# A change to a kernel

A Trainium2 kernel in Tile for eight cores. Each change is traced through the code before it is run; then its result is given, and at the end why.

## The inputs

From the reference program:

~~~python
D_MODEL = 2048
BATCH = 1
SEQ = 512
DEPTH = 2
N_MIXERS = 2
N_FOX = (DEPTH + 1) // 2
N_RWKV = DEPTH // 2
FOX_HEAD_DIM = 64
FOX_HEADS = D_MODEL // FOX_HEAD_DIM
Q_BLOCK = 128
RWKV_HEAD_DIM = 64
RWKV_HEADS = D_MODEL // RWKV_HEAD_DIM
DECAY_LORA = max(32, int(round(1.8 * math.sqrt(D_MODEL) / 32)) * 32)
ICLR_LORA = max(32, int(round(1.8 * math.sqrt(D_MODEL) / 32)) * 32)
VRES_LORA = max(32, int(round(1.3 * math.sqrt(D_MODEL) / 32)) * 32)
N_SHIFT_MIX = 6
NORM_EPS = 1e-6
LNX_EPS = 64e-5
kernel_name = "fox_rwkv7_interleaved_adaln_trunk"
_drawn_inputs = setup_float32
def setup_float32(seed: int = 0) -> dict:
    key = jax.random.key(0)
    ks = iter(jax.random.split(key, 40))
    D, H = D_MODEL, FOX_HEADS
    def nrm(shape, scale):
        return jax.random.normal(next(ks), shape, jnp.float32) * scale
    def uni(shape, lo, hi):
        return jax.random.uniform(next(ks), shape, jnp.float32, minval=lo, maxval=hi)
    return {
        "x": nrm((BATCH, SEQ, D), 1.0),
        "c": nrm((BATCH, D), 1.0),
        "norm_w": 1.0 + nrm((DEPTH, D), 0.02),
        "w_mod": nrm((DEPTH, D, 3 * D), D ** -0.5),
        "b_mod": nrm((DEPTH, 3 * D), 0.02),
        "fox_w_in": nrm((N_FOX, D, 4 * D + H), D ** -0.5),
        "fox_b_f": uni((N_FOX, H), 1.0, 4.0),
        "fox_q_norm_w": 1.0 + nrm((N_FOX, FOX_HEAD_DIM), 0.02),
        "fox_k_norm_w": 1.0 + nrm((N_FOX, FOX_HEAD_DIM), 0.02),
        "fox_w_out": nrm((N_FOX, D, D), D ** -0.5),
        "rwkv_mu": uni((N_RWKV, N_SHIFT_MIX, D), 0.0, 1.0),
        "rwkv_w_in": nrm((N_RWKV, 4, D, D), D ** -0.5),
        "rwkv_w0": uni((N_RWKV, D), -6.0, -1.0),
        "rwkv_w1": nrm((N_RWKV, D, DECAY_LORA), D ** -0.5),
        "rwkv_w2": nrm((N_RWKV, DECAY_LORA, D), 0.5 * DECAY_LORA ** -0.5),
        "rwkv_a0": nrm((N_RWKV, D), 0.1),
        "rwkv_a1": nrm((N_RWKV, D, ICLR_LORA), D ** -0.5),
        "rwkv_a2": nrm((N_RWKV, ICLR_LORA, D), 0.5 * ICLR_LORA ** -0.5),
        "rwkv_v0": nrm((N_RWKV, D), 0.1),
        "rwkv_v1": nrm((N_RWKV, D, VRES_LORA), D ** -0.5),
        "rwkv_v2": nrm((N_RWKV, VRES_LORA, D), 0.5 * VRES_LORA ** -0.5),
        "rwkv_k_k": 0.85 + nrm((N_RWKV, D), 0.02),
        "rwkv_k_a": 1.0 + nrm((N_RWKV, D), 0.02),
        "rwkv_r_k": nrm((N_RWKV, RWKV_HEADS, RWKV_HEAD_DIM), 0.1),
        "rwkv_lnx_w": 1.0 + nrm((N_RWKV, D), 0.02),
        "rwkv_lnx_b": nrm((N_RWKV, D), 0.02),
        "rwkv_w_out": nrm((N_RWKV, D, D), D ** -0.5),
    }
def setup_float32(seed=0):
    import zlib
    import numpy as np
    out = dict(_drawn_inputs(seed))
    spreads = {}
    factors = {'norm_w': 3.114,
     'fox_q_norm_w': 8.0,
     'fox_k_norm_w': 8.0,
     'rwkv_a0': 3.169,
     'rwkv_v0': 2.924,
     'rwkv_lnx_w': 40.631,
     'rwkv_lnx_b': 39.123,
     'rwkv_k_k': 4.902,
     'rwkv_k_a': 2.676}
    for name, (base, spread) in spreads.items():
        noise = np.random.default_rng([zlib.crc32(name.encode()), seed]).standard_normal(out[name].shape)
        drawn = base * np.exp(spread * noise) if base else spread * noise
        out[name] = __import__('jax').numpy.asarray(drawn.astype(out[name].dtype))
    for name, factor in factors.items():
        out[name] = (out[name] * factor).astype(out[name].dtype)
    return out
def setup_inputs():
    return {k: jnp.asarray(v).astype(jnp.bfloat16) for k, v in setup_float32(0).items()}
~~~

## The kernel

This version passes the check below. Parts that the changes do not touch are left out, as marked.

~~~python
import math
import numpy as np
import ml_dtypes
from concourse import mybir
import concourse.bass as bass
BF = mybir.dt.bfloat16
F32 = mybir.dt.float32
F16 = mybir.dt.float16
ALU = mybir.AluOpType
ACT = mybir.ActivationFunctionType
AX = mybir.AxisListType
RG = [list(range(8))]
C8 = ("core_a", "core_b", "hbm")
LNEXP = "natural_log_exp_and_others"
def input_shard_spec():
    s1 = (None, C8)
    return {
        "rwkv_mu": (None, None, C8),
        "rwkv_w_in": (None, None, None, C8),
        "rwkv_w1": (None, C8, None),
        "rwkv_a1": (None, C8, None),
        "rwkv_v1": (None, C8, None),
# ... lines 23 to 32 left out
def _const_table():
# ... lines 34 to 39 left out
    def add(name, a):
        nonlocal n
        a = np.broadcast_to(np.asarray(a, np.float32), (128, a.shape[1]))
        off[name] = (n, n + a.shape[1])
        cols.append(a)
        n += a.shape[1]
    add("id", (p == j) * 1.0)
# ... lines 47 to 56 left out
    for h in range(4):
        add("sel%d" % h, ((p % 32 == h) & (p < 96)) * np.ones((1, 128)))
    return np.concatenate(cols, axis=1).astype(ml_dtypes.bfloat16), off
def kernel(tc, ins, outs):
    nc = tc.nc
    V, A, G, T = nc.vector, nc.scalar, nc.gpsimd, nc.tensor
    tab_np, off = _const_table()
    NT = tab_np.shape[1]
    tab = nc.inline_tensor(tab_np, name="const_tab")
    out = outs[0][0]
    def exchange(dst, src, pattern, kind):
        with tc.collective(replica_groups=RG, shared_outs=[dst], sems=1) as cc:
            (r,) = cc.sems
            inc = cc.remote_dma_broadcast_einops(dst, src, remote_sem=r, **{kind: pattern})
            cc.wait_inc(r, inc, acquire=[dst])
    from contextlib import ExitStack
    with tc.sbuf_pool(name="k", bufs=1) as kp, tc.sbuf_pool(name="w", bufs=1) as wp, \
            tc.sbuf_pool(name="fox", bufs=2) as fx, tc.psum_pool(name="ps", bufs=1) as pp:
        es = ExitStack()
        ea = es.enter_context(tc.sbuf_pool(name="early", bufs=2, reuse_waits="tile"))
        def big(shape, dt=BF):
            return fx.tile(shape, dt, name="bigt", tag="A", bufs=6)
        def ps(X, shape=(128, 512), dt=F32, tag="w"):
            return pp.tile(list(shape), dt, name="pst", tag=tag + X, bufs={"w": 3, "y": 1}[tag])
# ... lines 81 to 83 left out
        rc = kp.tile([16, 128], BF, name="rc")
        ld(out=rc[:], in_=ch(ins["c"][0]))
        ctab = kp.tile([128, NT], BF, name="ctab")
        cb = lambda n: ctab[:, off[n][0]:off[n][1]]
        ld(out=ctab[:, 0:128], in_=tab[:, 0:128])
        rb = kp.tile([20, 128], BF, name="rb")
# ... lines 90 to 98 left out
        ld(out=rb[0:16, :], in_=ch(ins["norm_w"][0]))
        xs = [big([128, 2, 2048]) for _ in range(2)]
        xsrc = lambda t: ins["x"][0][t * 128:(t + 1) * 128, :]
        for t in range(2):
            ld(out=xs[0][:, t, :], in_=xsrc(t))
        rr = kp.tile([38, 128], BF, name="rr")
        rq = kp.tile([2, 128], BF, name="rq")
        idb = cb("id")
        idf = kp.tile([128, 128], F32, name="idf")
        V.tensor_copy(out=idf[:], in_=idb)
        idh = kp.tile([128, 128], F16, name="idh")
        V.tensor_scalar(out=idh[:], in0=idb, scalar1=1.0, scalar2=None, op0=ALU.mult)
        ones = kp.tile([128, 128], BF, name="ones")
        G.memset(ones[:], 1.0)
        zeroc = kp.tile([128, 1], F32, name="zeroc")
        G.memset(zeroc[:], 0.0)
        eps_t = kp.tile([128, 1], F32, name="eps_t")
        V.memset(eps_t[:], 1e-6)
        lxe = kp.tile([128, 1], F32, name="lxe")
        V.memset(lxe[:], 64e-5)
        lnb = kp.tile([128, 1], F32, name="lnb")
        V.memset(lnb[:], 0.5 * math.log(2.0 ** 20))
        col = kp.tile([128, 76], F32, name="col")
        def cols(src, n, a):
            p = ps("B", (128, n), BF)
            T.transpose(p[:], src[:], idb[0:n, 0:n])
            V.tensor_copy(out=col[:, a:a + n], in_=p[:])
        cols(rc, 16, 0)
        th = kp.tile([128, 16], F32, name="thc")
        cact = kp.tile([128, 16], F16, name="cact")
        V.tensor_scalar(out=th[:], in0=col[:, 0:16], scalar1=-80.0, scalar2=None, op0=ALU.max)
        A.activation(out=th[:], in_=th[:], func=ACT.Exp, scale=-1.0)
        V.tensor_scalar(out=th[:], in0=th[:], scalar1=1.0, scalar2=None, op0=ALU.add)
        V.reciprocal(out=th[:], in_=th[:])
        V.tensor_tensor(out=cact[:], in0=th[:], in1=col[:, 0:16], op=ALU.mult)
        cols(rb, 20, 16)
        pm = ps("A", (128, 4))
        for b in range(4):
            for k in range(16):
                T.matmul(pm[:, b:b + 1], lhsT=wm0[k // 8][:, k % 8, b * 128:(b + 1) * 128], rhs=cact[:, k:k + 1], start=(k == 0), stop=(k == 15))
        mod0 = kp.tile([128, 4], F32, name="mod0")
        V.tensor_tensor(out=mod0[:], in0=pm[:], in1=col[:, 32:36], op=ALU.add)
        mall = kp.tile([128, 8, 4], F32, name="mall")
        exchange(mall[:], mod0[:], "R p f -> S p R f", "repeat")
        g0 = kp.tile([128, 8, 2], F32, name="g0")
        G.tensor_scalar(out=g0[:], in0=mall[:, :, 2:4], scalar1=1.0, scalar2=None, op0=ALU.add)
        G.tensor_tensor(out=g0[:], in0=g0[:], in1=col[:, 16:32].rearrange("p (r b) -> p r b", b=2), op=ALU.mult)
        V.tensor_copy(out=xs[1][0:1, 0, 0:1], in_=mod0[0:1, 0:1])
        V.tensor_copy(out=xs[1][0:1, 1, 0:1], in_=mod0[0:1, 0:1])
        for t in range(2):
            ld(out=xs[1][:, t, :], in_=xsrc(2 + t))
        fwv = ins["fox_w_in"][0].rearrange("(k p) n -> p k n", p=128)
        fw = []
        for j in range(2):
            fw.append(big([128, 16, 256]))
            if j == 0:
                V.tensor_copy(out=fw[0][0:1, 0, 0:1], in_=mod0[0:1, 0:1])
                V.tensor_copy(out=fw[0][0:1, 8, 0:1], in_=mod0[0:1, 0:1])
            if j == 1:
                ld(out=ctab[:, 128:NT], in_=tab[:, 128:NT])
                for i, n in enumerate(("fox_q_norm_w", "fox_k_norm_w")):
                    for r in range(2):
                        ld(out=rq[i:i + 1, r * 64:r * 64 + 64], in_=ins[n][0:1, :])
                ld(out=rr[10:22, :], in_=ins["rwkv_mu"][0].rearrange("i (k p) -> (i k) p", p=128))
            for half in range(2):
                ld(out=fw[j][:, half * 8:half * 8 + 8, :], in_=fwv[:, half * 8:half * 8 + 8, bass.ds(pid * 256 + j * 2048, 256)])
        wf = ea.tile([128, 16, 4], BF, name="wf", bufs=1)
        ld(out=wf[:], in_=fwv[:, :, bass.ds(pid * 4 + 8192, 4)])
        bft = kp.tile([1, 4], BF, name="bft")
        ld(out=bft[:], in_=ins["fox_b_f"][0:1, :])
        for j in range(2, 4):
            fw.append(big([128, 16, 256]))
            ld(out=fw[j][:], in_=fwv[:, :, bass.ds(pid * 256 + j * 2048, 256)])
        wmr = []
        for l, m in ((0, 2), (1, 0), (1, 1), (1, 2)):
            d = big([128, 16, 256])
            ld(out=d[:], in_=wmv[l][:, :, bass.ds(pid * 256 + m * 2048, 256)])
            wmr.append(d)
        xo = ea.tile([128, 4, 256], BF, name="xo", bufs=1)
        ld(out=xo[:], in_=ins["x"][0].rearrange("(t p) d -> p t d", p=128)[:, :, bass.ds(pid * 256, 256)])
        wout0 = fx.tile([128, 16, 256], BF, name="wout0", bufs=1)
        ld(out=wout0[:], in_=ins["fox_w_out"][0].rearrange("(k p) n -> p k n", p=128))
        l1w = wp.tile([128, 2, 256], BF, name="l1w")
        for n, o, w in (("rwkv_w1", 0, 96), ("rwkv_a1", 96, 96), ("rwkv_v1", 192, 64)):
            ld(out=l1w[:, :, o:o + w], in_=ins[n][0].rearrange("(k p) n -> p k n", p=128))
        l2w = wp.tile([96, 3, 256], BF, name="l2w")
        for i, (n, w) in enumerate((("rwkv_w2", 96), ("rwkv_a2", 96), ("rwkv_v2", 64))):
            ld(out=l2w[0:w, i, :], in_=ins[n][0])
        for i, (l, m) in enumerate(((0, 2), (1, 0), (1, 1), (1, 2))):
            ld(out=rr[2 * i:2 * i + 2, :], in_=ch(ins["b_mod"][l][bass.ds(pid * 256 + m * 2048, 256)]))
        ld(out=rr[8:10, :], in_=ch(ins["norm_w"][1][bass.ds(pid * 256, 256)]))
        for i, n in enumerate(("rwkv_w0", "rwkv_a0", "rwkv_v0", "rwkv_k_k", "rwkv_k_a", "rwkv_r_k", "rwkv_lnx_w", "rwkv_lnx_b")):
            src = ins[n][0]
            if n == "rwkv_r_k":
                src = src.rearrange("h n -> (h n)")
            ld(out=rr[22 + 2 * i:24 + 2 * i, :], in_=ch(src))
        rwv = ins["rwkv_w_in"][0].rearrange("j (k p) n -> j p k n", p=128)
        rw = {j: wp.tile([128, 16, 256], BF, name="rw%d" % j) for j in range(4)}
        wout1 = wp.tile([128, 16, 256], BF, name="wout1")
        def late_loads(gate):
            for j in (1, 2, 0, 3):
                V.tensor_copy(out=rw[j][0:1, 0, 0:1], in_=gate)
            V.tensor_copy(out=wout1[0:1, 0, 0:1], in_=gate)
            for j in (1, 2, 0, 3):
                ld(out=rw[j][:], in_=rwv[j])
            ld(out=wout1[:], in_=ins["rwkv_w_out"][0].rearrange("(k p) n -> p k n", p=128))
        def rstd(dst, src, n, nm):
            t1 = kp.tile([128, n], F32, name=nm + "a")
            A.activation(out=t1[:], in_=src, func=ACT.Ln, scale=1.0 / 2048, bias=eps_t[:])
            A.activation(out=dst, in_=t1[:], func=ACT.Exp, scale=-0.5)
        hT = ea.tile([128, 16, 512], F16, name="hT", bufs=1)
        junk = ea.tile([128, 1024], BF, name="junk", bufs=1)
        junk2 = ea.tile([128, 1024], BF, name="junk2", bufs=1)
        for hf in range(2):
            ssq = kp.tile([128, 2, 2], F32, name="ssq%d" % hf)
            dg = ea.tile([128, 2, 128], F16, name="dg")
            for t in range(2):
                A.activation(out=junk[:], in_=xs[hf][:, t, 0:1024], func=ACT.Square, accum_out=ssq[:, t, 0:1])
                V.scalar_tensor_tensor(out=junk2[:], in0=xs[hf][:, t, 1024:2048], scalar=1.0, in1=xs[hf][:, t, 1024:2048], op0=ALU.mult, op1=ALU.mult, accum_out=ssq[:, t, 1:2])
            sst = kp.tile([128, 2], F32, name="sst%d" % hf)
            V.tensor_tensor(out=sst[:], in0=ssq[:, :, 0], in1=ssq[:, :, 1], op=ALU.add)
            rx = kp.tile([128, 2], F32, name="rx%d" % hf)
            rstd(rx[:], sst[:], 2, "rx%d" % hf)
            for t in range(2):
                V.tensor_scalar(out=dg[:, t, :], in0=idb, scalar1=rx[:, t:t + 1], scalar2=None, op0=ALU.mult)
            for k2 in range(8):
                pt = ps("AB"[k2 % 2], (128, 2, 256))
                for kk in range(2):
                    k = k2 * 2 + kk
                    for t in range(2):
                        T.matmul(pt[:, kk, t * 128:(t + 1) * 128], lhsT=xs[hf][:, t, k * 128:(k + 1) * 128], rhs=dg[:, t, :], start=True, stop=True, skip_group_check=True)
                for kk in range(2):
                    k = k2 * 2 + kk
                    o = hT[:, k, hf * 256:(hf + 1) * 256]
                    if k2 % 2 == 0:
                        A.activation(out=o, in_=pt[:, kk, :], func=ACT.Identity, scale=g0[:, k // 2, k % 2:k % 2 + 1], bias=mall[:, k // 2, k % 2:k % 2 + 1])
                    else:
                        V.tensor_scalar(out=o, in0=pt[:, kk, :], scalar1=g0[:, k // 2, k % 2:k % 2 + 1], scalar2=mall[:, k // 2, k % 2:k % 2 + 1], op0=ALU.mult, op1=ALU.add)
        cols(rq, 2, 74)
        def proj(X, lhs, rhs, m=128, tag="w"):
            p = ps(X, tag=tag)
            for k in range(16):
                T.matmul(p[0:m, :], lhsT=lhs(k), rhs=rhs(k), start=(k == 0), stop=(k == 15))
            return p
        qk = {}
        for j, nm in ((0, "q"), (1, "k")):
            dst = fx.tile([128, 2, 512], F16, name="qk" + nm, bufs=1)
            qk[nm] = dst
            wcol = kp.tile([128, 1], F32, name="wc" + nm)
            V.tensor_scalar(out=wcol[:], in0=col[:, 74 + j:75 + j], scalar1=(0.125 if nm == "q" else 1.0), scalar2=None, op0=ALU.mult)
            for b in range(2):
                p = proj("A", lambda k: fw[j][:, k, b * 128:(b + 1) * 128], lambda k: hT[:, k, :])
                sq = ea.tile([128, 512], BF, name="sq")
                A.activation(out=sq[:], in_=p[:], func=ACT.Square)
                pn = ps("B")
                T.matmul(pn[:], lhsT=cb("blk"), rhs=sq[:], start=True, stop=True)
                ln = ea.tile([128, 512], F32, name="ln")
                A.activation(out=ln[:], in_=pn[:], func=ACT.Ln, scale=1.0 / 64, bias=eps_t[:])
                rs = ea.tile([128, 512], F32, name="rs")
                A.activation(out=rs[:], in_=ln[:], func=ACT.Exp, scale=-0.5)
                V.scalar_tensor_tensor(out=dst[:, b, :], in0=p[:], scalar=wcol[:], in1=rs[:], op0=ALU.mult, op1=ALU.mult)
        wf3 = ea.tile([128, 16, 68], BF, name="wf3", bufs=1)
        G.memset(wf3[:], 0.0)
        for i in range(3):
            G.tensor_copy(out=wf3[:, :, i * 32:i * 32 + 4], in_=wf[:])
        pf = proj("A", lambda k: wf3[:, k, :], lambda k: hT[:, k, :], 68)
        pb = ps("B", (128, 1))
        b3 = kp.tile([1, 68], BF, name="b3")
        G.memset(b3[:], 0.0)
        for i in range(3):
            G.tensor_copy(out=b3[0:1, i * 32:i * 32 + 4], in_=bft[:])
        T.matmul(pb[0:68, :], lhsT=b3[:], rhs=ones[0:1, 0:1], start=True, stop=True)
        bf_c = kp.tile([128, 1], F32, name="bf_c")
        V.tensor_copy(out=bf_c[0:68, :], in_=pb[0:68, :])
        fab = ea.tile([68, 512], F32, name="fab", bufs=1)
        fmn = ea.tile([68, 512], F32, name="fmn", bufs=1)
        A.activation(out=fab[:], in_=pf[0:68, :], func=ACT.Abs, bias=bf_c[0:68, :])
        A.activation(out=fab[:], in_=fab[:], func=ACT.Exp, scale=-1.0)
        A.activation(out=fab[:], in_=fab[:], func=ACT.Ln, bias=1.0)
        V.tensor_scalar(out=fmn[:], in0=pf[0:68, :], scalar1=bf_c[0:68, :], scalar2=0.0, op0=ALU.add, op1=ALU.min)
        cum = ea.tile([68, 512], F32, name="cum", bufs=1)
        V.tensor_tensor_scan(out=cum[:], data0=fmn[:], data1=fab[:], initial=0.0, op0=ALU.add, op1=ALU.subtract)
        chi = ea.tile([68, 512], BF, name="chi", bufs=1)
        cmd = ea.tile([68, 512], BF, name="cmd", bufs=1)
        cr = fx.tile([68, 512], BF, name="cr", bufs=1)
        V.tensor_scalar(out=chi[:], in0=cum[:], scalar1=-1.0, scalar2=None, op0=ALU.mult)
        V.scalar_tensor_tensor(out=fmn[:], in0=cum[:], scalar=-1.0, in1=chi[:], op0=ALU.mult, op1=ALU.subtract)
        V.tensor_copy(out=cmd[:], in_=fmn[:])
        V.tensor_copy(out=cr[0:32, :], in_=chi[0:32, :])
        V.tensor_copy(out=cr[32:64, :], in_=cmd[32:64, :])
        V.tensor_tensor(out=cr[64:68, :], in0=fmn[64:68, :], in1=cmd[64:68, :], op=ALU.subtract)
        vT = kp.tile([128, 2, 512], BF, name="vT")
        vtok = fx.tile([128, 4, 256], BF, name="vtok", bufs=1)
        for b in range(2):
            p = proj("A", lambda k: fw[2][:, k, b * 128:(b + 1) * 128], lambda k: hT[:, k, :])
            A.activation(out=vT[:, b, :], in_=p[:], func=ACT.Copy)
            pt = ps("B", (128, 4, 128), BF)
            for t in range(4):
                T.transpose(pt[:, t, :], vT[:, b, t * 128:(t + 1) * 128], idb)
            V.tensor_copy(out=vtok[:, :, b * 128:(b + 1) * 128], in_=pt[:])
        ogs, oall, pos = [], [], []
        zs = fx.tile([128, 2, 512], BF, name="zs", bufs=1)
        def sigmoid(zc):
            A.activation(out=zc, in_=zc, func=ACT.Exp, scale=-1.0)
            A.activation(out=zc, in_=zc, func=ACT.Ln, bias=1.0)
            A.activation(out=zc, in_=zc, func=ACT.Exp, scale=-1.0)
        def zfox(hf):
            p = ps("B", (128, 2, 256), tag="y")
            for b in range(2):
                for k in range(16):
                    T.matmul(p[:, b, :], lhsT=fw[3][:, k, b * 128:(b + 1) * 128], rhs=hT[:, k, hf * 256:(hf + 1) * 256], start=(k == 0), stop=(k == 15), skip_group_check=True)
                    if k % 4 == 3:
                        yield
            tz = ea.tile([128, 2, 256], F32, name="ln")
            V.tensor_scalar(out=tz[:], in0=p[:], scalar1=-80.0, scalar2=None, op0=ALU.max)
            sigmoid(tz[:])
            V.tensor_tensor(out=zs[:, :, hf * 256:(hf + 1) * 256], in0=tz[:], in1=p[:], op=ALU.mult)
            yield
        units = [(0, [0, 2]), (0, [1, 3]), (1, [0, 2]), (1, [1, 3])] + [(i, [h]) for i in (2, 3) for h in range(4)]
        def score(u):
            i, hs = units[u]
            n, nk = len(hs), (i + 1) * 128
            s = ps("A", (128, n, nk))
            for j, h in enumerate(hs):
                b, hp = h // 2, h % 2
                P = slice(hp * 64, hp * 64 + 64)
                T.matmul(s[:, j, :], lhsT=cb("sel%d" % h)[0:68, :], rhs=cr[:, 0:nk], start=True, stop=False, skip_group_check=True)
                T.matmul(s[:, j, nk - 128:nk], lhsT=idb, rhs=cb("caus"), start=False, stop=False, skip_group_check=True)
                T.matmul(s[:, j, :], lhsT=qk["q"][P, b, i * 128:(i + 1) * 128], rhs=qk["k"][P, b, 0:nk], start=False, stop=True, skip_group_check=True)
            nm = fx.tile([128, n], F32, name="nm", bufs=3)
            V.tensor_reduce(out=nm[:], in_=s[:], axis=AX.X, op=ALU.max, negate=True)
            return s, nm
        def expo(u, s, nm):
            i, hs = units[u]
            n, nk = len(hs), (i + 1) * 128
            pr = fx.tile([128, n, nk], F16, name="pr", bufs=3)
            rsum = fx.tile([128, n], F32, name="rsum", bufs=3)
            for j in range(n):
                A.activation(out=pr[:, j, :], in_=s[:, j, :], func=ACT.Exp, bias=nm[:, j:j + 1], accum_out=rsum[:, j:j + 1])
            return pr, rsum
        def diag(u, rsum):
            n = len(units[u][1])
            ri = fx.tile([128, n], F32, name="ri", bufs=3)
            V.reciprocal(out=ri[:], in_=rsum[:])
            dgi = fx.tile([128, n, 128], F16, name="dgi", bufs=2)
            for j in range(n):
                V.tensor_scalar(out=dgi[:, j, :], in0=idh[:], scalar1=ri[:, j:j + 1], scalar2=None, op0=ALU.mult)
            return dgi
        def trans(u, pr, dgi):
            i, hs = units[u]
            n, nk = len(hs), (i + 1) * 128
            pt = ps("A", (128, n, nk))
            for j in range(n):
                for kb in range(i + 1):
                    T.matmul(pt[:, j, kb * 128:(kb + 1) * 128], lhsT=pr[:, j, kb * 128:(kb + 1) * 128], rhs=dgi[:, j, :], start=True, stop=True, skip_group_check=True)
            return pt
        def evac(u, pt):
            i, hs = units[u]
            n, nk = len(hs), (i + 1) * 128
            pT = fx.tile([128, n, nk], F16, name="pT", bufs=2)
            if u % 3 != 2:
                A.activation(out=pT[:], in_=pt[:], func=ACT.Copy)
            else:
                V.tensor_copy(out=pT[:], in_=pt[:])
            return pT
        def pvmm(u, pT):
            i, hs = units[u]
            if i % 2 == 0 and hs[0] == 0:
                pos.append(ps("A", (128, 2, 256), tag="y"))
            for j, h in enumerate(hs):
                b, hp = h // 2, h % 2
                P = slice(hp * 64, hp * 64 + 64)
                for kb in range(i + 1):
                    T.matmul(pos[-1][P, b, (i % 2) * 128:(i % 2) * 128 + 128], lhsT=vtok[:, kb, h * 64:(h + 1) * 64], rhs=pT[:, j, kb * 128:(kb + 1) * 128], start=(kb == 0), stop=(kb == i), skip_group_check=True)
        def finish_og(hf):
            og = fx.tile([128, 2, 256], BF, name="og", bufs=2)
            V.tensor_tensor(out=og[:], in0=pos[-1][:], in1=zs[:, :, hf * 256:(hf + 1) * 256], op=ALU.mult)
            oa = big([128, 8, 2, 256])
            exchange(oa[:], og[:], "R p b t -> S p R b t", "repeat")
            oall.append(oa)
            return og
        def attention():
            ex = expo(0, *score(0))
            pT = None
            for u in range(len(units)):
                nx = score(u + 1) if u + 1 < len(units) else None
                yield
                if u > 0:
                    pvmm(u - 1, pT)
                if u == 4:
                    yield "half"
                dgi = diag(u, ex[1])
                pt = trans(u, ex[0], dgi)
                ex = expo(u + 1, *nx) if nx else None
                pT = evac(u, pt)
            pvmm(len(units) - 1, pT)
            yield "half"
        def run(*gens):
            gens = list(gens)
            while gens:
                for g in list(gens):
                    try:
                        next(g)
                    except StopIteration:
                        gens.remove(g)
        modr = kp.tile([128, 8], F32, name="modr")
        g1 = kp.tile([128, 2], F32, name="g1")
        grow = kp.tile([128, 256], F32, name="grow")
        xoT = fx.tile([128, 2, 512], BF, name="xoT", bufs=1)
        ka = kp.tile([128, 4], F32, name="ka")
        def modrest():
            cols(rr, 38, 36)
            V.tensor_copy(out=ka[:, 0:2], in_=col[:, 66:68])
            V.tensor_scalar(out=ka[:, 2:4], in0=col[:, 66:68], scalar1=-1.0, scalar2=1.0, op0=ALU.mult, op1=ALU.add)
            for b in range(2):
                pt = ps("B", (128, 4, 128), BF)
                for t in range(4):
                    T.transpose(pt[:, t, :], xo[:, t, b * 128:(b + 1) * 128], idb)
                A.activation(out=xoT[:, b, :], in_=pt[:].rearrange("p t c -> p (t c)"), func=ACT.Copy)
                yield
            prm = ps("B", (128, 8))
            for b in range(8):
                for k in range(16):
                    T.matmul(prm[:, b:b + 1], lhsT=wmr[b // 2][:, k, (b % 2) * 128:(b % 2) * 128 + 128], rhs=cact[:, k:k + 1], start=(k == 0), stop=(k == 15))
                    if k == 15:
                        yield
            V.tensor_tensor(out=modr[:], in0=prm[:], in1=col[:, 36:44], op=ALU.add)
            V.scalar_tensor_tensor(out=g1[:], in0=modr[:, 4:6], scalar=1.0, in1=col[:, 44:46], op0=ALU.add, op1=ALU.mult)
            yield
            pg = ps("B", (128, 256))
            for b in range(2):
                T.matmul(pg[:, b * 128:(b + 1) * 128], lhsT=modr[:, 6 + b:7 + b].broadcast_to([128, 128]), rhs=idf[:], start=True, stop=True)
            A.activation(out=grow[:], in_=pg[:], func=ACT.Copy)
            yield
        man = tc.manual_schedule(engines={mybir.EngineType.PE, mybir.EngineType.Activation, mybir.EngineType.DVE})
        man.__enter__()
        ga = attention()
        zg = zfox(0)
        while True:
            r = next(ga)
            for _ in range(3):
                next(zg, None)
            if r == "half":
                break
        run(zg)
        og0 = finish_og(0)
        fill = [modrest(), zfox(1)]
        for n in range(4):
            next(ga)
            for _ in range(6):
                if fill and next(fill[0], "end") == "end":
                    fill.pop(0)
            if n == 0:
                late_loads(og0[0:1, 0, 0:1])
# ... lines 453 to 460 left out
        HP = [slice(0, 64), slice(64, 128)]
        hlast = kp.tile([128, 2, 2], F16, name="hlast")
        V.memset(hlast[:], 0.0)
        S = kp.tile([128, 2, 64], F32, name="S")
        V.memset(S[:], 0.0)
        Sb0 = kp.tile([128, 2, 64], BF, name="Sb0")
        V.memset(Sb0[:], 0.0)
        state = {"Sb": Sb0}
        def f32t():
            return wk.tile([128, 2, 256], F32, name="f32t", bufs=4)
        def b16t():
            return wk.tile([128, 2, 256], BF, name="b16t", bufs=5)
        mids = {}
        def mid(hf):
            X = "BA"[hf]
# ... lines 476 to 478 left out
            for c in range(2):
                for r in range(8):
                    if hf == 0 and r % 4 == 0 and (c or r):
                        yield
                    for b in range(2):
                        T.matmul(px[:, c, :], lhsT=wout0[:, r * 2 + b, c * 128:(c + 1) * 128], rhs=oall[hf][:, r, b, :], start=(r == 0 and b == 0), stop=(r == 7 and b == 1), skip_group_check=True)
            yield "px"
            x1T = wk.tile([128, 2, 256], F32, name="x1T", bufs=1)
            for c in range(2):
                V.scalar_tensor_tensor(out=x1T[:, c, :], in0=px[:, c, :], scalar=modr[:, c:c + 1], in1=xoT[:, c, hf * 256:(hf + 1) * 256], op0=ALU.mult, op1=ALU.add)
            sqx = b16t()
            A.activation(out=sqx[:], in_=x1T[:], func=ACT.Square)
            pss = ps(X, (128, 2))
            for t in range(2):
                for c in range(2):
                    T.matmul(pss[:, t:t + 1], lhsT=sqx[:, c, t * 128:(t + 1) * 128], rhs=ones[:, 0:1], start=(c == 0), stop=(c == 1))
            st1 = kp.tile([128, 2], F32, name="st1%d" % hf)
            V.tensor_copy(out=st1[:], in_=pss[:])
            sta = kp.tile([128, 8, 2], F32, name="sta%d" % hf)
            exchange(sta[:], st1[:], "R p f -> S p R f", "repeat")
            gx = f32t()
            for c in range(2):
                A.activation(out=gx[:, c, :], in_=x1T[:, c, :], func=ACT.Copy, scale=g1[:, c:c + 1])
            x1k = wk.tile([128, 2, 256], F32, name="x1k", bufs=2)
            pt = ps(X, (128, 2, 256))
            for c in range(2):
                for t in range(2):
                    T.transpose(pt[:, t, c * 128:(c + 1) * 128], x1T[:, c, t * 128:(t + 1) * 128], idf[:])
            A.activation(out=x1k[:], in_=pt[:], func=ACT.Copy)
            d["x1k"] = x1k
            yield
            sts = kp.tile([128, 2], F32, name="sts%d" % hf)
            V.tensor_reduce(out=sts[:], in_=sta[:].rearrange("p r t -> p t r"), axis=AX.X, op=ALU.add)
            r1 = kp.tile([128, 2], F32, name="r1%d" % hf)
            rstd(r1[:], sts[:], 2, "r1%d" % hf)
            pr1 = ps(X, (128, 256))
            for t in range(2):
                T.matmul(pr1[:, t * 128:(t + 1) * 128], lhsT=r1[:, t:t + 1].broadcast_to([128, 128]), rhs=idf[:], start=True, stop=True)
            hq = wk.tile([128, 2, 258], F16, name="hq", bufs=1)
            V.tensor_copy(out=hq[:, :, 0:2], in_=hlast[:])
# ... lines 519 to 523 left out
            xx = wk.tile([128, 2, 256], F16, name="xx", bufs=1)
            V.tensor_tensor(out=xx[:], in0=hq[:, :, 1:257], in1=hq[:, :, 2:258], op=ALU.subtract)
            def mixof(i):
                m = wk.tile([128, 2, 256], F16, name="mix", bufs=3)
                for c in range(2):
                    V.tensor_scalar(out=m[:, c, :], in0=xx[:, c, :], scalar1=col[:, 46 + 2 * i + c:47 + 2 * i + c], scalar2=None, op0=ALU.mult)
                V.tensor_tensor(out=m[:], in0=m[:], in1=hq[:, :, 2:258], op=ALU.add)
                return m
            def gather(i, m):
                g = big([128, 8, 2, 256], F16)
                exchange(g[:], m[:], "R p b t -> S p R b t", "repeat")
                d[i] = g
            lpart = wk.tile([96, 3, 256], BF, name="lpart", bufs=1)
# ... lines 537 to 539 left out
            def lora1(m, idx, o, w):
                p = ps(X, (128, 256))
                for c in range(2):
                    T.matmul(p[0:w, :], lhsT=l1w[:, c, o:o + w], rhs=m[:, c, :], start=(c == 0), stop=(c == 1))
                if w < 96:
                    V.memset(lpart[64:96, idx, :], 0.0)
                A.activation(out=lpart[0:w, idx, :], in_=p[0:w, :], func=ACT.Copy)
# ... lines 547 to 551 left out
            lrec = wk.tile([96, 8, 3, 32], BF, name="lrec", bufs=1)
            exchange(lrec[:], lpart[:], "R p j (S t) -> S p R j t", "rearrange")
            yield
            lsum = wk.tile([96, 3, 32], F32, name="lsum", bufs=1)
            V.tensor_reduce(out=lsum[:], in_=lrec[:].rearrange("p r j t -> p j t r"), axis=AX.X, op=ALU.add)
            lhid = wk.tile([96, 3, 32], BF, name="lhid", bufs=1)
            lt = kp.tile([96, 32], F32, name="lt%d" % hf)
            V.tensor_scalar(out=lt[:], in0=lsum[:, 0, :], scalar1=-40.0, scalar2=None, op0=ALU.max)
            A.activation(out=lt[:], in_=lt[:], func=ACT.Exp, scale=-2.0)
            V.tensor_scalar(out=lt[:], in0=lt[:], scalar1=1.0, scalar2=None, op0=ALU.add)
            V.reciprocal(out=lt[:], in_=lt[:])
            V.tensor_scalar(out=lhid[:, 0, :], in0=lt[:], scalar1=2.0, scalar2=-1.0, op0=ALU.mult, op1=ALU.add)
            V.tensor_copy(out=lhid[:, 1:3, :], in_=lsum[:, 1:3, :])
            hall = wk.tile([96, 8, 3, 32], BF, name="hall", bufs=2)
# ... lines 566 to 573 left out
        def rwkv(hf):
            X = "BA"[hf]
            d = mids[hf]
            def t2(nm, dt=BF, bufs=2):
                return wk.tile([128, 2, 256], dt, name=nm, bufs=bufs)
            def projh(j, i):
                p = ps(X, (128, 2, 256), tag="y")
                for b in range(2):
                    for k in range(16):
                        T.matmul(p[:, b, :], lhsT=rw[j][:, k, b * 128:(b + 1) * 128], rhs=d[i][:, k // 2, k % 2, :], start=(k == 0), stop=(k == 15), skip_group_check=True)
                return p
            def lora2(idx, w):
                p = ps(X, (128, 2, 256))
                for b in range(2):
                    T.matmul(p[:, b, :], lhsT=l2w[0:w, idx, b * 128:(b + 1) * 128], rhs=d["hall"][0:w, :, idx, :], start=True, stop=True, skip_group_check=True)
                return p
            def blk(rhs):
                p = ps(X, (128, 2, 256))
                T.matmul(p[:].rearrange("p b t -> p (b t)"), lhsT=cb("blk"), rhs=rhs[:].rearrange("p b t -> p (b t)"), start=True, stop=True)
                return p
            Ep = wk.tile([128, 2, 4, 65], BF, name="Ep", bufs=2)
            En = wk.tile([128, 2, 4, 64], BF, name="En", bufs=1)
            Ft = kp.tile([128, 2, 5], F32, name="Ft%d" % hf)
# ... lines 597 to 610 left out
            cum_ = wk.tile([128, 2, 258], F32, name="cumS", bufs=1)
# ... lines 612 to 614 left out
            D = wk.tile([128, 2, 4, 65], F32, name="D", bufs=1)
# ... lines 616 to 621 left out
            fd = wk.tile([128, 2, 5], F32, name="fd", bufs=1)
# ... lines 623 to 649 left out
            def m4(nm, dt=BF, bufs=2):
                return wk.tile([128, 8, 64], dt, name=nm, bufs=bufs)
            def prod(lhs, rhs):
                p = ps(X, (128, 8, 64))
                for j in range(8):
                    for P in HP:
                        T.matmul(p[P, j, :], lhsT=lhs(P, j), rhs=rhs(P, j), start=True, stop=True, skip_group_check=True)
                return p
            def fm(t):
                return lambda P, j: t[P, j // 4, (j % 4) * 64:(j % 4) * 64 + 64]
            def cm(t):
                return lambda P, j: t[P, j, :]
            Lm, X_, Y, MT, QB, QK = m4("Lm", bufs=1), m4("X", bufs=1), m4("Y"), m4("MT"), m4("QB"), m4("QK")
            yield
# ... lines 664 to 668 left out
            Lo = {l: wk.tile([128, 8, 64], BF, name="Lo", bufs=3) for l in (2, 4, 8, 16, 32)}
# ... lines 670 to 675 left out
            for l in (2, 4, 8, 16, 32):
                p = prod(cm(Lo[l]), cm(Y))
                PT = m4("PT", bufs=1)
                A.activation(out=PT[:], in_=p[:], func=ACT.Copy)
                py_ = prod(cm(X_), cm(PT))
                px_ = prod(cm(PT), cm(X_)) if l < 32 else None
                V.tensor_tensor(out=Y[:], in0=py_[:], in1=Y[:], op=ALU.add)
                if px_ is not None:
# ... lines 684 to 690 left out
            for b in range(2):
                V.tensor_scalar(out=tv[:, b, :], in0=p[:, b, :], scalar1=col[:, 62 + b:63 + b], scalar2=-80.0, op0=ALU.add, op1=ALU.max)
            sigmoid(tv[:])
            vv = t2("vv")
# ... lines 695 to 699 left out
            BF_, KF_ = b16t(), b16t()
# ... lines 701 to 703 left out
            V.tensor_tensor(out=ce(KF_[:]), in0=ce(Km[:]), in1=fb, op=ALU.mult)
            for src, dst in ((BF_, Bk), (KF_, Kk), (vv, Vk)):
                p = prod(fm(src), lambda P, j: idq[P, :])
                A.activation(out=dst[:], in_=p[:], func=ACT.Copy)
            p = prod(fm(Km), fm(Am))
            V.tensor_tensor(out=MT[:], in0=p[:], in1=mb("us"), op=ALU.mult)
# ... lines 710 to 714 left out
            for b in range(2):
                V.scalar_tensor_tensor(out=rk[:, b, :], in0=prr[:, b, :], scalar=col[:, 68 + b:69 + b], in1=kpr[:, b, :], op0=ALU.mult, op1=ALU.mult)
            p = blk(rk)
            V.tensor_tensor(out=bon[:], in0=p[:], in1=vv[:], op=ALU.mult)
# ... lines 719 to 732 left out
            if hf == 1:
                Sn = wk.tile([128, 2, 64], BF, name="Sb")
# ... lines 735 to 739 left out
            for c in range(4):
                pgc = ps(X, (128, 2, 64))
                for b in range(2):
                    j, o = b * 4 + c, slice(c * 64, c * 64 + 64)
                    for P in HP:
                        T.matmul(pgc[P, b, :], lhsT=MT[P, j, :], rhs=Vk[P, j, :], start=True, stop=False, skip_group_check=True)
                        T.matmul(pgc[P, b, :], lhsT=Am[P, b, o], rhs=Sb[P, b, :], start=False, stop=True, skip_group_check=True)
                Gs = wk.tile([128, 2, 64], BF, name="Gs")
                V.tensor_copy(out=Gs[:], in_=pgc[:])
                pu = ps(X, (128, 2, 64))
                for b in range(2):
                    for P in HP:
                        T.matmul(pu[P, b, :], lhsT=Y[P, b * 4 + c, :], rhs=Gs[P, b, :], start=True, stop=True, skip_group_check=True)
                Us = wk.tile([128, 2, 64], BF, name="Us")
                V.tensor_copy(out=Us[:], in_=pu[:])
                if not (hf == 1 and c == 3):
                    pd = ps(X, (128, 2, 64))
                    for b in range(2):
                        for P in HP:
                            T.matmul(pd[P, b, :], lhsT=Kk[P, b * 4 + c, :], rhs=Vk[P, b * 4 + c, :], start=True, stop=False, skip_group_check=True)
                            T.matmul(pd[P, b, :], lhsT=Bk[P, b * 4 + c, :], rhs=Us[P, b, :], start=False, stop=True, skip_group_check=True)
                    Sn = wk.tile([128, 2, 64], BF, name="Sb")
                    for b in range(2):
# ... lines 763 to 765 left out
                for b in range(2):
                    o = slice(c * 64, (c + 1) * 64)
                    for P in HP:
                        T.matmul(py[P, b, o], lhsT=Sb[P, b, :], rhs=Rm[P, b, o], start=True, stop=False, skip_group_check=True)
                        T.matmul(py[P, b, o], lhsT=Vk[P, b * 4 + c, :], rhs=QK[P, b * 4 + c, :], start=False, stop=False, skip_group_check=True)
                        T.matmul(py[P, b, o], lhsT=Us[P, b, :], rhs=QB[P, b * 4 + c, :], start=False, stop=True, skip_group_check=True)
                Sb = Sn
                yield
# ... lines 774 to 776 left out
            pc = ps(X, (128, 2, 256))
            T.matmul(pc[:].rearrange("p b t -> p (b t)"), lhsT=cb("cen"), rhs=yb[:].rearrange("p b t -> p (b t)"), start=True, stop=True)
            sq = b16t()
            A.activation(out=sq[:], in_=pc[:], func=ACT.Square)
            pvv = blk(sq)
            ln = f32t()
            A.activation(out=ln[:], in_=pvv[:], func=ACT.Ln, scale=1.0 / 64, bias=lxe[:])
            A.activation(out=ln[:], in_=ln[:], func=ACT.Exp, scale=-0.5)
            yg = t2("yg", bufs=1)
            for b in range(2):
                V.scalar_tensor_tensor(out=ln[:, b, :], in0=pc[:, b, :], scalar=col[:, 70 + b:71 + b], in1=ln[:, b, :], op0=ALU.mult, op1=ALU.mult)
                V.scalar_tensor_tensor(out=ln[:, b, :], in0=ln[:, b, :], scalar=col[:, 72 + b:73 + b], in1=bon[:, b, :], op0=ALU.add, op1=ALU.add)
            V.tensor_tensor(out=yg[:], in0=ln[:], in1=zs1[:], op=ALU.mult)
            ya = big([128, 8, 2, 256])
            exchange(ya[:], yg[:], "R p b t -> S p R b t", "repeat")
            yield "yg"
            for t in range(2):
# ... lines 794 to 797 left out
                xo2 = wk.tile([128, 256], F32, name="xo2", bufs=1)
                V.tensor_tensor(out=xo2[:], in0=pf2[:], in1=grow[:], op=ALU.mult)
                x2 = wk.tile([128, 256], BF, name="x2", bufs=1)
# ... lines 801 to 805 left out
        def upto(g, tag):
            while next(g) != tag:
                pass
        def mix(g, tag, h, htag):
            a = b = False
            while not (a and b):
                if not a:
                    a = next(g) == tag
                if not b:
                    b = next(h) == htag
        m0, m1 = mid(0), mid(1)
        a = b = False
        next(m0)
        while not (a and b):
            if not a:
                a = next(ga) == "half"
            if not b:
                b = next(m0) == "px"
        next(m0)
        finish_og(1)
        man.__exit__(None, None, None)
        next(m0)
        next(m0)
        upto(m1, "px")
        r0 = rwkv(0)
        next(r0)
        next(m1)
        for _ in range(4):
            next(r0)
        next(m1)
        next(m0)
        next(r0)
        next(m1)
        next(m1)
        upto(r0, "levels")
        r1 = rwkv(1)
        mix(r0, "chain", r1, "levels")
        mix(r0, "yg", r1, "chain")
        upto(r1, "yg")
# ... lines 845 to 848 left out
~~~

## The check

Each version is built for the chip and then run in the instruction-level simulator with its race detector on. The run must end, and the outputs must be finite and agree with the reference within bounds. A version can fail by a data race, a semaphore race, a deadlock, NaN or inf, wrong values, a read of memory that it has not written, or a refusal by the build. The simulator fills memory that was never written with NaN and refuses most reads of bytes that still belong to an earlier tile. Tile gives a tile its slot at its first write; tiles of one tag take their slots in the order in which the code first writes them, while other ready work may be reordered; a deadlock over slots is found when the kernel is built. The race detector takes semaphore waits and drains, with what follows from them, as order. Queue order serves between TensorE's matmuls and transposes, except in the row-tile case below; on another engine it does not order a compute instruction's write after an earlier compute instruction's read, whatever the distance. It also counts as data races, when nothing orders them, two engines on one PSUM bank and 32-partition quadrant, reads included; two matmuls from different row tiles of one tiling mode into one bank and quadrant; and two Pool instructions in which different Q7 cores both read or both write the same 16 partitions, the cores being counted from each operand's start partition. A wait on an engine's compute instruction covers its earlier compute instructions. Most reads of SBUF or PSUM bytes last written under another tensor's name are refused, padding included.

## Change 1, to the kernel above

~~~diff
--- before.py
+++ after.py
@@ -141,8 +141,6 @@
         mall = kp.tile([128, 8, 4], F32, name="mall")
         exchange(mall[:], mod0[:], "R p f -> S p R f", "repeat")
         g0 = kp.tile([128, 8, 2], F32, name="g0")
-        G.tensor_scalar(out=g0[:], in0=mall[:, :, 2:4], scalar1=1.0, scalar2=None, op0=ALU.add)
-        G.tensor_tensor(out=g0[:], in0=g0[:], in1=col[:, 16:32].rearrange("p (r b) -> p r b", b=2), op=ALU.mult)
         V.tensor_copy(out=xs[1][0:1, 0, 0:1], in_=mod0[0:1, 0:1])
         V.tensor_copy(out=xs[1][0:1, 1, 0:1], in_=mod0[0:1, 0:1])
         for t in range(2):
@@ -209,9 +207,8 @@
         hT = ea.tile([128, 16, 512], F16, name="hT", bufs=1)
         junk = ea.tile([128, 1024], BF, name="junk", bufs=1)
         junk2 = ea.tile([128, 1024], BF, name="junk2", bufs=1)
-        for hf in range(2):
+        def stats(hf):
             ssq = kp.tile([128, 2, 2], F32, name="ssq%d" % hf)
-            dg = ea.tile([128, 2, 128], F16, name="dg")
             for t in range(2):
                 A.activation(out=junk[:], in_=xs[hf][:, t, 0:1024], func=ACT.Square, accum_out=ssq[:, t, 0:1])
                 V.scalar_tensor_tensor(out=junk2[:], in0=xs[hf][:, t, 1024:2048], scalar=1.0, in1=xs[hf][:, t, 1024:2048], op0=ALU.mult, op1=ALU.mult, accum_out=ssq[:, t, 1:2])
@@ -219,6 +216,14 @@
             V.tensor_tensor(out=sst[:], in0=ssq[:, :, 0], in1=ssq[:, :, 1], op=ALU.add)
             rx = kp.tile([128, 2], F32, name="rx%d" % hf)
             rstd(rx[:], sst[:], 2, "rx%d" % hf)
+            return rx
+        rxs = [stats(0)]
+        V.scalar_tensor_tensor(out=g0[:], in0=mall[:, :, 2:4], scalar=1.0, in1=col[:, 16:32].rearrange("p (r b) -> p r b", b=2), op0=ALU.add, op1=ALU.mult)
+        tc.no_sync_barrier()
+        rxs.append(stats(1))
+        for hf in range(2):
+            dg = ea.tile([128, 2, 128], F16, name="dg")
+            rx = rxs[hf]
             for t in range(2):
                 V.tensor_scalar(out=dg[:, t, :], in0=idb, scalar1=rx[:, t:t + 1], scalar2=None, op0=ALU.mult)
             for k2 in range(8):
@@ -430,8 +435,6 @@
                 T.matmul(pg[:, b * 128:(b + 1) * 128], lhsT=modr[:, 6 + b:7 + b].broadcast_to([128, 128]), rhs=idf[:], start=True, stop=True)
             A.activation(out=grow[:], in_=pg[:], func=ACT.Copy)
             yield
-        man = tc.manual_schedule(engines={mybir.EngineType.PE, mybir.EngineType.Activation, mybir.EngineType.DVE})
-        man.__enter__()
         ga = attention()
         zg = zfox(0)
         while True:
@@ -823,7 +826,6 @@
                 b = next(m0) == "px"
         next(m0)
         finish_og(1)
-        man.__exit__(None, None, None)
         next(m0)
         next(m0)
         upto(m1, "px")
~~~

### Trace

1. The hunks in order.
   - Hunk 1 removes two Pool instructions that wrote `g0` from `mall` and `col[:, 16:32]`. The tile `g0` (fp32, 128x8x2, pool `k`) stays declared.
   - Hunk 2 turns the first half of the `hf` loop into `stats(hf)`, touching `ssq`, `sst`, `rx`, `junk`, `junk2` and the `rstd` temporaries. The `dg` allocation moves to the later loop.
   - Hunk 3 calls `stats(0)`, writes `g0` with one VectorE `scalar_tensor_tensor`, calls `tc.no_sync_barrier()`, calls `stats(1)`, then loops over `dg` and the matmuls.
   - Hunks 4 and 5 remove entry to and exit from `manual_schedule` for PE, Activation and DVE.

2. Is `g0` the same value? Before: `g0 = mall[:, :, 2:4] + 1.0`, then times `col[:, 16:32]`. After: `(in0 add 1.0) mult in1`, with `in0=mall[:, :, 2:4]` of shape 128x8x2 and `in1` rearranged with b=2 to 128x8x2. Same arithmetic, fp32 throughout. Both inputs are SBUF and start at partition 0, so the quadrants agree. The immediate 1.0 is legal, and the `grow` and `g1` lines use the same op forms.

3. Who writes the inputs before the read? `mall` is written by `exchange(mall[:], mod0[:], ...)`, whose `cc.wait_inc(r, inc, acquire=[dst])` precedes in program order. `col[:, 16:32]` is written by `cols(rb, 20, 16)`, which fills columns 16 to 35. Both come before. The first readers of `g0` are the `A.activation(... scale=g0[...])` and `V.tensor_scalar` lines inside the later `hf` loop, after the write. The declaration without an early write is harmless, since the slot comes at the first write and pool `k` has bufs=1 under its own name.

4. Do the two stats calls share tiles wrongly? Names `ssq%d`, `sst%d`, `rx%d` and `rx%da` are distinct for hf 0 and 1, so `rxs[0]` survives `stats(1)`. `junk` and `junk2` are single tiles written repeatedly by one engine each and never read; Tile tracks WAW on them. `xs[1]` loads come after the gate copies and before `stats(1)` reads, unchanged.

5. The `dg` tag: pool `early`, bufs=2, two allocations, one per `hf`. First writes are in order hf 0 then hf 1, two slots for two tiles. The closure of `rx` in the loop is `rxs[hf]`, so index 0 and 1 both exist. No loop consumer of `sst` or `ssq` remains.

6. What does `tc.no_sync_barrier()` do? By its name it fixes scheduling order without semaphores. Could it block something needed? All program text before it (loads, exchange, `stats(0)`, `g0`) stands ahead of it, all after it behind. Dependencies run forward in program text, so ordering by text adds no cycle. Slot releases: in the printed lines, before the barrier `big` has been written as xs 2, fw 4 and wmr 4, which is 10 tiles against `bufs=6`.

7. Follow that further. Each wmr load needs a slot freed by the release of an xs or fw tile. xs[0] is last read by the matmul `lhsT=xs[hf][:, t, ...]` in the `hf` loop, textually after the barrier. The write `ld(out=d[:], ...)` of wmr[0] is textually before the barrier. If the barrier requires every earlier instruction to be scheduled before any later one, wmr[0] waits for a slot whose release sits behind the barrier, and the barrier waits for wmr[0].

8. Does the barrier reach those loads? The gates count toward it: `V.tensor_copy(out=xs[1]...)`, and the `ld` instructions. In the text before the change no barrier stood between, so the scheduler could hold the wmr loads and run the matmuls first. `ld` itself is in left-out lines 81 to 83, so its queue is not visible; a barrier confined to each engine's own order would hold only same-queue items. If `ld` issues on SP, the instructions after the barrier on SP include other loads, while PE, ACT and DVE could pass on. Then xs[0] would be freed by PE and no cycle arises. Which holds depends on the builder; the Trainium skill does not say.

9. The removed manual schedule: it fixed PE, Activation and DVE in text order from attention to `finish_og(1)`. Without it Tile's scheduler orders by priority, with all semaphores still generated. Slot order: tags `wA` 3 and `yA` 1, `wB` 3 and `yB` 1 make eight banks. With `yB`, `zfox(0)` is evacuated by `zs` before the `zfox(1)` first write; with `yA`, `pos` for hf 0 is read by `finish_og(0)` before hf 1. In text order each allocation's predecessor has its reader earlier, for instance `s` of unit u+1 held while `pt` of unit u is written: at most three `wA` tiles live. First-write order is preserved, so no cycle arises from reordering.

10. Accumulation under reordering: `score` opens `start=True` on `s[:, j, :]`, then j=1 starts in the same bank after j=0 stopped, and PE order matters only within one tile, kept by tile dependencies. `pvmm` heads use partitions 0-63 and 64-127 of one bank; K is 128 rows there, so no row-tile mixture. `score` uses 64-row operands at hp 0 and 1 in the same tile, for units with heads `[0, 2]` or `[1, 3]`: one hp per tile, so one row tile per bank.

11. Weighing. The arithmetic, the operands and the removed schedule close. The open place is the barrier of step 6 against the six tag-A slots: xs, fw and wmr, ten tiles, are first written textually before it while the releases of xs and fw lie after it. A barrier ordering all engines gives a slot cycle, which the build would find; a per-engine order would let PE free xs[0]. The name says an ordering point for the schedule without semaphores, which fits the all-instruction reading, and the cycle would then be certain on every schedule. The forecast leans to a deadlock found at build.

Verdict before the run: it deadlocks (chance of passing: 30 in 100).

### Result

The version deadlocked.

~~~text
concourse.bass_interp.DeadlockException: Deadlock detected!
Tile bigt_260 (needed by I-261, InstDMACopy from kernel.py::173) is waiting for a slot of tag 'A' of pool 'fox' (bufs=6); all of that tag's slots are held by bigt_126, bigt_127, bigt_238, bigt_243, bigt_256, bigt_258.
If the tiles on a line above must be live at the same time, raise bufs= for their tag or give some of them another tag.
Core 0, ins I-263, InstDMACopy from kernel.py::173 deadlocked waiting for instruction I-261, InstDMACopy from kernel.py::173 to start in instruction I-263
Core 0, ins I-265, InstDMACopy from kernel.py::173 deadlocked waiting for instruction I-263, InstDMACopy from kernel.py::173 to start in instruction I-265
Core 0, ins I-269, InstDMACopy from kernel.py::176 deadlocked waiting for instruction I-267, InstDMACopy from kernel.py::173 to start in instruction I-269
Core 0, ins I-280, InstDMACopy from kernel.py::186 deadlocked waiting for instruction I-269, InstDMACopy from kernel.py::176 to start in instruction I-280
Core 0, ins I-281, InstDMACopy from kernel.py::186 deadlocked waiting for instruction I-280, InstDMACopy from kernel.py::186 to start in instruction I-281
Core 0, ins I-282, InstDMACopy from kernel.py::186 deadlocked waiting for instruction I-281, InstDMACopy from kernel.py::186 to start in instruction I-282
Core 0, ins I-284, InstDMACopy from kernel.py::187 deadlocked waiting for instruction I-283, InstDMACopy from kernel.py::186 to start in instruction I-284
Core 0, ins I-313, InstTileBarrier from kernel.py::222 deadlocked waiting for instruction I-281, InstDMACopy from kernels/tile_o
~~~

## Trying a fix

Step 7 found it: bigt_260 is wmr[0], loaded by I-261 at line 173; bigt_126 to bigt_258 are xs and fw. Barrier I-313 at line 222 waits for loads queued behind it. The four wmr loads must follow the barrier, which keeps its ordering.

~~~diff
--- before.py
+++ after.py
@@ -168,9 +168,4 @@
             fw.append(big([128, 16, 256]))
             ld(out=fw[j][:], in_=fwv[:, :, bass.ds(pid * 256 + j * 2048, 256)])
-        wmr = []
-        for l, m in ((0, 2), (1, 0), (1, 1), (1, 2)):
-            d = big([128, 16, 256])
-            ld(out=d[:], in_=wmv[l][:, :, bass.ds(pid * 256 + m * 2048, 256)])
-            wmr.append(d)
         xo = ea.tile([128, 4, 256], BF, name="xo", bufs=1)
         ld(out=xo[:], in_=ins["x"][0].rearrange("(t p) d -> p t d", p=128)[:, :, bass.ds(pid * 256, 256)])
@@ -221,4 +216,9 @@
         V.scalar_tensor_tensor(out=g0[:], in0=mall[:, :, 2:4], scalar=1.0, in1=col[:, 16:32].rearrange("p (r b) -> p r b", b=2), op0=ALU.add, op1=ALU.mult)
         tc.no_sync_barrier()
+        wmr = []
+        for l, m in ((0, 2), (1, 0), (1, 1), (1, 2)):
+            d = big([128, 16, 256])
+            ld(out=d[:], in_=wmv[l][:, :, bass.ds(pid * 256 + m * 2048, 256)])
+            wmr.append(d)
         rxs.append(stats(1))
         for hf in range(2):
~~~

Before the barrier, tag A now holds two xs and four fw tiles, exactly its six slots. The wmr loads come after it, where the reads that release xs and fw can be scheduled too. The tag's order stays xs, fw, wmr, oa, and no space is added. The remaining risk is the removed manual schedule: a PSUM or pool deadlock that the first one hid could appear in the attention part. That risk is moderate. Chance of passing: 76 in 100.

The patched version passed the check.

The run confirms that the printed cycle is gone and that the kernel passes with the barrier kept and `manual_schedule` removed; the patched version was not run on a chip. The patch cures the fault for the check. It gives up only text order: the `wmr` loads now follow the loads of `xo`, `wout0`, `l1w`, `l2w` and `rr`, and the barrier. A barrier above the `wmr` loads, with `stats(0)` and `g0`, would break this cycle too. In "waits for loads queued behind it", the loads stand behind I-261 and before the barrier, not behind the barrier.

## Why change 1 failed

The rule comes from the message: the barrier waits for a load that stands before it, and the complete lines print such a wait as one for the load "to start". A tile first written before the barrier therefore needs a slot that is free, or one whose last use also stands before it. Before the change no printed barrier lay between the `wmr` loads and the matmuls that read `xs`, so those matmuls could be scheduled while the loads waited.

On a chip. The build stops while the instructions are being ordered, so no program exists and nothing reaches a chip.

The trace in hindsight. The forecast was right. Steps 6 and 7 decided it. Step 8 left open whether the barrier reaches loads, with `ld` in left-out lines; the message settles it, since the barrier waits for a DMA copy.

Step 2 is false where it says that the `grow` line uses the same op form: `grow` is written by `A.activation(out=grow[:], in_=pg[:], func=ACT.Copy)`, and only the `g1` line is a `scalar_tensor_tensor` with an added 1.0. Step 10 is false in "at hp 0 and 1 in the same tile": the heads of `[0, 2]` both have hp 0 and those of `[1, 3]` both have hp 1, as its own "one hp per tile" then says. Its conclusion "one row tile per bank" leaves out the 128-row `idb` and 68-row `sel` matmuls, which write the same bank. Neither slip touches the deadlock.

Step 9 rested on a partial slot argument. The patched version also lacks the manual schedule and passed, which bears out its conclusion that no deadlock follows, though not each part of the argument.

To carry over. When a change adds a schedule barrier, count for each tag the tiles first written before it against `bufs`, and check that every slot needed there is free or has its last use before the barrier too.
